# A change to a kernel

A Trainium2 kernel in raw Bass. Each change is traced through the code before it is run; then its result is given, and at the end why.

## The inputs

From the reference program:

~~~python
D_MODEL = 1024
BATCH = 1
SEQ = 512
DEPTH = 2
GRID_W = 64
CTX_LEN = 256
HEAD_DIM = 64
N_Q_HEADS = 8
N_KV_HEADS = 2
GQA_GROUP = N_Q_HEADS // N_KV_HEADS
ATTN_WIDTH = N_Q_HEADS * HEAD_DIM
KV_WIDTH = N_KV_HEADS * HEAD_DIM
CONV_GROUPS = 4
CONV_WIDTH = CONV_GROUPS * 64
CONV_K = 3
FOURIER_GROUPS = 4
FOURIER_GROUP_DIM = 64
FOURIER_WIDTH = FOURIER_GROUPS * FOURIER_GROUP_DIM
N_BRANCHES = 3
D_FF = 4 * D_MODEL
Q_BLOCK = 128
ROPE_THETA = 10000.0
ROPE_HALF = HEAD_DIM // 2
EPS = 1e-6
N_MOD = 6
OFF_B = 0
OFF_C = OFF_B + CONV_WIDTH
OFF_X = OFF_C + CONV_WIDTH
OFF_F = OFF_X + CONV_WIDTH
OFF_Q = OFF_F + FOURIER_WIDTH
OFF_K = OFF_Q + ATTN_WIDTH
OFF_V = OFF_K + KV_WIDTH
OFF_G = OFF_V + KV_WIDTH
IN_WIDTH = OFF_G + N_BRANCHES * D_MODEL
N_EVEN = (DEPTH + 1) // 2
N_ODD = DEPTH // 2
CONF_WIDTH = D_MODEL // 2
CONF_KERNEL = 31
LRU_WIDTH = D_MODEL // 2
LRU_HEADS = 8
LRU_HEAD_DIM = LRU_WIDTH // LRU_HEADS
LRU_CONV = 4
LRU_C = 8.0
AB_OUT = CONF_WIDTH + LRU_WIDTH
def setup_inputs(seed=0):
    out = dict(first_inputs(seed))
    for name, value in second_inputs(seed + 1).items():
        if name != "x":
            out[name + "_2"] = value
    return out
def setup_inputs(seed=0):
    import zlib
    import numpy as np
    out = dict(_drawn_inputs(seed))
    spreads = {}
    factors = {'ctx': 2.874,
     'g_q': 8.0,
     'g_k': 8.0,
     'conf_ln_b_2': 3.896,
     'lru_b_a_2': 22.341,
     'lru_b_x_2': 8.0}
    for name, (base, spread) in spreads.items():
        noise = np.random.default_rng([zlib.crc32(name.encode()), seed]).standard_normal(out[name].shape)
        drawn = base * np.exp(spread * noise) if base else spread * noise
        out[name] = __import__('jax').numpy.asarray(drawn.astype(out[name].dtype))
    for name, factor in factors.items():
        out[name] = (out[name] * factor).astype(out[name].dtype)
    return out
~~~

## The kernel

This version passes the check below. Parts that the changes do not touch are left out, as marked.

~~~python
from contextlib import ExitStack
import numpy as np
import concourse.bass as bass
from concourse import mybir
F32 = mybir.dt.float32
F32R = mybir.dt.float32r
ALU = mybir.AluOpType
ACT = mybir.ActivationFunctionType
AX_X = mybir.AxisListType.X
P = 128
D = 1024
KB = D // P
SEQ = 512
CTX = 256
DEPTH = 2
HEAD = 64
N_HEADS = 8
N_MOD = 6
FF = 4096
FF2 = 2816
EPS = 1e-6
R = 4
TILE = KB * P
LEAD = 3
FFN_GROUPS = ((0, 8), (8, 8), (16, 6))
FFN_TILES = sum(2 * n + KB for _, n in FFN_GROUPS)
KT_ALL = (SEQ + CTX) // P
Z_B, Z_C, Z_X, Z_F, Z_Q, Z_K = 0, 2, 4, 6, 8, 12
FIRST = 2 * KB
FIRST_IN_RING = {10: 0, 11: 1, 12: 2, 13: 3}
HALF_GROUPS = {(0, "ctx"): (0, 8, 16), (0, "main"): (1, 0, 0), (1, "main"): (1, 0, 0)}
MOD_STEPS = tuple((i, k, s) for i in range(N_MOD) for k in range(KB) for s in range(2 if i < 2 else 1))
MOD_AT = tuple(u for u in range(60) for _ in range(2 if u % 16 == 4 else 1))
MOD_BUFFERS = 3
assert len(MOD_STEPS) == len(MOD_AT)
def mod_last(i, k):
    return max(n for n, (a, b, _) in enumerate(MOD_STEPS) if (a, b) == (i, k))
SHIFT = 96
FRONT = (Z_F, Z_F + 1, Z_K, Z_Q, "dft", Z_Q + 1, "mix", Z_Q + 2, Z_Q + 3,
         Z_C, Z_X, Z_B, Z_C + 1, Z_X + 1, Z_B + 1, Z_K + 1)
HEAD_BLOCKS = (Z_K, Z_Q, Z_Q + 1, Z_Q + 2, Z_Q + 3)
M_ORDER = (6, 7, 0, 1, 2, 3, 4, 5)
CONF_WIDTH = 31
QK_ORDER = (0, 4, 1, 5, 2, 6, 3, 7)
WARM, WARM_MIXED, WARM_POST = (4, 2, 8), (0, 2, 11), (2, 2, 11)
PE_TAPS = tuple(range(1, 17))
# ... lines 47 to 52 stand in the diff
    return 2 if stream == "main" else 1
def fill_tiles(layer, stream):
    of, g0, n = HALF_GROUPS[layer, stream]
    out = []
    for i in range(16):
        out.append(("gate", i))
        for g in range(g0 + n * i // 16, g0 + n * (i + 1) // 16):
            out += [("mod", 2 * g), ("mod", 2 * g + 1)]
        if i % 4 == 3:
            out.append(("branch", i // 4))
    return out
def vector_columns():
    cols, at = {}, 0
    for name, n in (
        ("c", 8), ("c_ctx", 8), ("b_mod0", 48), ("b_mod1", 48),
        ("g1_0", 8), ("g1_1", 8), ("g2_0", 8), ("g2_1", 8),
        ("w_conv0", 6), ("w_conv1", 6), ("gq0", 1), ("gq1", 1), ("gk0", 1), ("gk1", 1),
        ("pre_mix0", 8), ("pre_mix1", 8), ("post_mix0", 8), ("post_mix1", 8),
        ("pre_ffn0", 8), ("pre_ffn1", 8), ("post_ffn0", 8), ("post_ffn1", 8),
        ("ab_b", 16), ("conf_w", 31 * 4), ("conf_b", 4), ("ln_g", 4), ("ln_b", 4),
        ("lru_w", 16), ("lru_b", 4), ("lru_ba", 4), ("lru_bx", 4), ("lru_lam", 4),
        ("ml_b", 16), ("ml_bg", 1), ("head_g", 8),
    ):
        cols[name] = (at, n)
        at += n
    return cols, at
VCOL, N_VCOL = vector_columns()
def plan():
    steps, at = [], 0
    def add(kind, n, layer=0, stream="main"):
        nonlocal at
        steps.append((kind, layer, stream, at))
        at += n
    def block(layer, stream):
        if (layer, stream) == (0, "main"):
            add("norm1", 0, layer, stream)
            add("roots", 0, 1, "ctx")
        add("front", 15 + mix_tiles(stream), layer, stream)
        add("attn", len(fill_tiles(layer, stream)), layer, stream)
        add("merge", 12, layer, stream)
        add("w_o", 8, layer, stream)
        if (layer, stream) == (0, "ctx"):
# ... lines 95 to 97 left out
    add("mod", FIRST)
    add("norm1", 0, 0, "ctx")
    block(0, "ctx")
    block(0, "main")
    add("kv_norm1", 2, 1, "main")
    block(1, "main")
# ... lines 104 to 117 left out
    return steps, at
def stream_tiles(w):
# ... lines 120 to 123 left out
    def dft():
# ... lines 125 to 127 left out
        for i, fn in enumerate((np.cos, np.sin)):
# ... lines 129 to 144 left out
    def fill(layer, stream):
        w_in, of = w["w_in"][layer], HALF_GROUPS[layer, stream][0]
        for kind, i in fill_tiles(layer, stream):
            if kind == "gate":
                cols(w_in, 14 * P + i % 2 * D + M_ORDER[i // 2] * P, 1)
            elif kind == "mod":
                part = w["w_mod"][of][i % 2 * 512:(i % 2 + 1) * 512, i // 2 * 256:(i // 2 + 1) * 256]
# ... lines 152 to 156 left out
    def lru_gates():
        t = np.zeros((P, 2, 4, P), np.float32)
        for i, name in enumerate(("lru_w_a_2", "lru_w_x_2")):
# ... lines 160 to 173 left out
    for kind, layer, stream, at in plan()[0]:
        assert at == len(out), (kind, at, len(out))
        if kind == "mod":
# ... lines 177 to 179 left out
        elif kind == "front":
            for block in FRONT:
                if block == "dft":
                    dft()
                elif block == "mix":
                    mix(SEQ if stream == "main" else CTX)
                else:
                    cols(w["w_in"][layer], block * P, 1)
        elif kind == "kv_norm1":
            cols(w["w_in"][layer], 12 * P, 2)
        elif kind == "attn":
# ... lines 191 to 287 left out
class Counts:
    def __init__(self):
        self.n, self.i, self.per, self.at = {}, None, {}, {}
    def now(self, sem, more=0):
        n = self.n.get(id(sem), 0) + more
        if self.i is not None and id(sem) in self.per:
# ... lines 294 to 296 left out
    def next(self, sem, n=1):
# ... lines 298 to 302 left out
    def leave(self, turns):
        for k, n in self.n.items():
            one = n - self.at.get(k, 0)
            assert one == self.per.get(k, 0), ("increments of one turn", one, self.per.get(k, 0))
            self.n[k] = self.at.get(k, 0) + turns * one
        self.i, self.per = None, {}
def build(nc, ws, vecs, mats, ropes, x_in, ctx_in, bv_in, out, upto=None):
    steps, n_tiles = plan()
    if upto is not None:
        n_tiles = steps[upto][3]
        steps = steps[:upto]
    with ExitStack() as stack:
        def sb(name, shape, dt=F32):
            return stack.enter_context(nc.sbuf_tensor(name, shape, dt))
        def sem(name):
            return stack.enter_context(nc.semaphore(name))
        raw = sb("raw", [P, R, TILE])
        w_hi = sb("w_hi", [P, R, TILE], F32R)
        w_lo = sb("w_lo", [P, R, TILE], F32R)
# ... lines 322 to 332 left out
        mod = sb("mod", [P, DEPTH, N_MOD * KB, 2])
# ... lines 334 to 385 left out
        w_hi_ready = sem("w_hi_ready")
        w_ready = sem("w_ready")
# ... lines 388 to 450 left out
        s_ln_rstd = sem("ln_rstd_ready")
        s_ln_spread = sem("ln_rstd_spread")
        s_ln = sem("ln_scaled")
        s_conf_hi = sem("conformer_upper")
        s_conf_lo = sem("conformer_lower")
        s_mix_sq = sem("mixed_squares_ready")
        s_mix_sum = sem("mixed_squares_added")
        s_h_sq = sem("residual_squares_ready")
        s_h_sum = sem("residual_squares_added")
        s_h_spread = sem("deferred_rstd_spread")
        s_h_rstd = sem("deferred_rstd_ready")
        s_scaled = sem("first_tiles_scaled")
        s_v_first = sem("first_values_ready")
        s_act = sem("activated")
        s_lam = sem("decay_ready")
        s_row = sem("gate_rows_ready")
        s_col = sem("gate_columns_ready")
        s_row_at = [sem(f"row_at_all_partitions{i}") for i in range(2)]
        s_gated = sem("numerator_gated")
        s_diag = sem("diagonal_ready")
        s_thr = sem("threshold_ready")
        s_normed = sem("head_normed")
        s_qk_hi = sem("qk_upper_ready")
        s_prod = sem("weights_ready")
        s_prod_hi = sem("weights_upper_ready")
        s_den = sem("denominator_ready")
        s_den_sq = sem("denominator_squared")
        s_total = sem("head_total_ready")
        s_acc = sem("squares_summed")
        s_rstd = sem("rstd_ready")
        s_rspread = sem("rstd_spread")
        s_first_in = [sem(f"first_mod_weights_loaded{t}") for t in range(FIRST)]
        s_first = sem("first_mod_weights_multiplied")
        s_first_rows = sem("first_mod_rows_copied")
        s_first_cols = sem("first_mod_columns_ready")
        s_xc_sq = sem("ctx_squares_ready")
        s_first_shift = sem("first_shift_ready")
        s_x_sq = sem("x_squares_ready")
        s_x_added = sem("x_squares_added")
        s_x_sum = sem("x_squares_summed")
        s_x_root = sem("x_roots_ready")
        s_mod_cols = sem("mod_columns_ready")
# ... lines 493 to 498 stand in the diff
            return SEQ if stream == "main" else CTX
        def x_of(stream):
            return x if stream == "main" else xc
        def first_row(i, half):
            return ring[:, 2 * i + half, :]
        def first_rows(i):
            return z[:, 8 + 2 * i:10 + 2 * i, :]
        def two_blocks(buf, b):
            return buf[:, b:b + 2, :].rearrange("p a b -> p (a b)")
        def first_tile(t):
            if t < R:
                return raw[:, t, :]
            if t < 2 * R:
                return two_blocks(x, 2 * (t - R))
            if t in FIRST_IN_RING:
                return raw[:, FIRST_IN_RING[t], :]
            return two_blocks(z, {8: 0, 9: 2, 14: 4, 15: 6}[t])
        def first_columns(i):
            return bank[2 + i][:, 0:2 * KB].rearrange("p (j s) -> p j s", s=2)
        bias_rows, bias_columns = scr[0:8, 1, 0:P], bank[2][:, 2 * KB:2 * KB + 8]
        xc_squares = z[:, 12:16, :].rearrange("p a b -> p (a b)")
        x_total = z[:, 0:2, CTX:]
        def x_square(k):
            return x_total if k == 0 else z[:, 2 + 2 * (k % 2):4 + 2 * (k % 2), CTX:]
        def summed(kind, layer, stream):
            return kind in ("roots", "norm2", "post_mix", "post_ffn") or (kind, layer) == ("pre_mix", 0)
        def first_roots(stream):
            return small[:, 56:60] if stream == "main" else small[:, 60:64]
        first_main = first_roots("main")
        CTX_BLOCKS = {**{56 + k: (k,) for k in range(6)}, 62: (6, 7)}
        CTX_LOWS = {**{57 + k: (k,) for k in range(5)}, 62: (5, 6), 63: (7,)}
        def ctx_normed(k):
            return z[:, k // 2 % 2, k % 2 * CTX:(k % 2 + 1) * CTX]
        def ctx_shift(k):
            return mod[:, 1, k:k + 1, 1:2].rearrange("p a b -> p (a b)")
        CTX_K, ctx_k_square = Z_B, z[:, Z_B + 1, :CTX]
        def summed_at(kind, layer, stream):
            return 0 if (kind, layer, stream) == ("roots", 0, "ctx") else 2
        root_cols, rstd_cols = small[:, 48:52], small[:, 52:56]
        def halves(ap):
            return ap.rearrange("p (g m) -> p g m", g=2)
        def by_parity(ap):
# ... lines 541 to 546 left out
        class Fill:
            def __init__(self, layer, stream, first, shares):
                self.first, self.T, self.layer, self.of = first, length(stream), layer, HALF_GROUPS[layer, stream][0]
                self.tiles = fill_tiles(layer, stream)
# ... lines 551 to 556 left out
                for t, (kind, i) in enumerate(self.tiles):
                    if kind != "mod" or i % 2 == 0:
                        self.job.append(len(self.reader))
                        for _ in range(4 if kind == "branch" else 1):
# ... lines 561 to 567 left out
                    if kind == "mod" and i % 2:
# ... lines 569 to 571 left out
                cost = {"gate": 8 * 3 * self.T, "branch": 8 * 3 * self.T, "mod": 8 * 256}
                total = sum(cost[kind] for kind, _ in self.tiles)
                self.ends, at = [0], 0
                for t, (kind, _) in enumerate(self.tiles):
                    for k in range(8):
                        at += cost[kind] / 8
                        while len(self.ends) < shares and at >= total * len(self.ends) / shares:
# ... lines 579 to 587 left out
        def shares(stream):
            return (5, 7) if stream == "main" else (3, 3)
        def fill_of(layer, stream, first):
            pro, per = shares(stream)
            return Fill(layer, stream, first, pro + per * N_HEADS)
        def branch_read(fl, pair_):
            t = fl.tiles.index(("branch", pair_))
            return fl.reader[fl.job[t] + 3][1]
        def rows_read(fl, half):
            t = fl.tiles.index(("mod", 2 * half))
            return fl.reader[fl.job[t]][1]
        def gate_read(fl, i):
            t = fl.tiles.index(("gate", i))
            return fl.reader[fl.job[t]][1]
        def fill_bank(h, i):
            job = 1 + 3 * h + (0 if h == 7 else i)
            return bank[2][:, :] if job % 2 else ring[:, 3, :]
        def turned_bank(h):
            return bank[2][:, :] if 3 * h % 2 else ring[:, 3, :]
        def head_root(n, w):
            return small[:, 8 * (n % 3):8 * (n % 3) + w]
        def head_rstd(n, w):
            return small[:, 24 + 8 * (n % 3):24 + 8 * (n % 3) + w]
        h_rstd = z[:, 10, :]
        def deferred(kind, layer):
            return 1 if kind == "ml_in" else 2 * layer
        scaled_before = (0, 2, 6)
        def projected(u):
            return scr[:, 0, :] if u == 0 else z[:, QK_ORDER[u - 1], :] if u < 9 else z[:, 15, :]
        def renormed(k):
            return z[:, (8, 9, 11)[k % 3], :]
        def first_raw(u):
            return z[:, 12 + u, :]
        def square_at(k, first, last=None):
            return scr[:, 2 if k == first else 3 if k == last else k % 2, :]
        def mod_weights(tile):
            b = 10 + 2 * (tile % MOD_BUFFERS)
            return z[:, b:b + 2, :].rearrange("p a b -> p (a b)")
        def mod_products(i, s):
            b = 2 + 2 * (2 * (i % 2) + s)
            return z[:, b:b + 2, :].rearrange("p a b -> p (a b)")
        def mod_sums(i):
# ... lines 630 to 635 stand in the diff
            turns = n // size
            turn[0] = None
            if first + turns * size + LEAD > n_tiles:
                turns -= 1
            if turns > 1:
                with eng.Fori(0, turns, 1) as i:
                    C.enter(i, per or {})
                    turn[0] = i
                    for u in range(size):
                        body(first + u, u, i * size)
                    C.leave(turns)
                turn[0] = None
            else:
                turns = 0
            for u in range(turns * size, n):
                body(first + u, u, 0)
        def at(ap, block, off):
            if isinstance(off, int):
                return ap[:, block, :]
            return ap[:, bass.ds(off + block, 1), :].rearrange("p o n -> p (o n)")
        @block.sync
        def _(sp):
            sp.dma_start(vec[:, :], vecs).then_inc(s_vec, 16)
            for t in range(FIRST):
                if t in FIRST_IN_RING:
                    sp.wait_ge(s_first, FIRST_IN_RING[t] + 1)
                sp.dma_start(first_tile(t), ws[t]).then_inc(s_first_in[t], 16)
                if t == R - 1:
                    sp.dma_start(mat[:, :], mats).then_inc(s_mat, 16)
                if t == 2 * R - 1:
                    sp.dma_start(xc[:, :, :], ctx_in.rearrange("(k p) t -> p k t", p=P)).then_inc(s_ctx, 16)
                    sp.dma_start(bias_rows, bv_in.rearrange("o (h p) -> (o h) p", p=P)).then_inc(s_bv, 16)
            for u, t in enumerate(FIRST_IN_RING):
                sp.wait_ge(s_first, t + 1)
                sp.dma_start(raw[:, u, :], ws[FIRST + u]).then_inc(loaded[u], 16)
            sp.dma_start(x[:, :, :], x_in.rearrange("(k p) t -> p k t", p=P)).then_inc(s_in, 16)
            def load(t, at_index, after):
                sp.wait_ge(w_ready, after)
                sp.dma_start(raw[:, t % R, :], at_index).then_inc(loaded[t % R], 16)
            def loads(a, b):
                with sp.Fori(0, (b - a) // R, 1) as i:
                    for u in range(R):
                        sp.wait_ge(w_ready, i * R + (a + u - R + 1))
                        sp.dma_start(raw[:, u, :], ws[bass.ds(i * R + (a + u), 1)].rearrange("o p n -> (o p) n"))\
                            .then_inc(loaded[u], 16)
            def mod_load(tile):
                if tile >= MOD_BUFFERS:
                    sp.wait_ge(s_mod_read, mod_last(*divmod(tile - MOD_BUFFERS, KB)) + 1)
                sp.dma_start(mod_weights(tile), ws[n_tiles + tile]).then_inc(s_mod_in[tile % MOD_BUFFERS], 16)
            mid = -(-ff_main // R) * R
            end = mid + 64
            loads(FIRST + R, mid)
            for t in range(mid, end):
                load(t, ws[t], t - R + 1)
                for tile in range(N_MOD * KB):
                    before = MOD_AT[mod_last(*divmod(tile - MOD_BUFFERS, KB))] if tile >= MOD_BUFFERS else -LEAD - R
                    if t == max(mid, ff_main + before + LEAD + R):
                        mod_load(tile)
            last = n_tiles // R * R
            loads(end, last)
            for t in range(last, n_tiles):
                load(t, ws[t], t - R + 1)
            for k in range(KB):
# ... lines 699 to 704 stand in the diff
            def split(c, off=0):
                t = c + LEAD
                if isinstance(off, int) and t >= n_tiles:
                    return
                act.wait_ge(loaded[t % R], off * (16 // R) + 16 * ((t - FIRST) // R + 1))
                act.wait_ge(tile_done, off + (t + 1))
                nc.scalar.activation(w_hi[:, t % R, :], raw[:, t % R, :], ACT.Copy).then_inc(w_hi_ready, 1)
            def done(c, off=0):
                act.wait_ge(tile_done, off + (c + 1 + R))
            def begun(at_tile):
                act.wait_ge(post, at_tile + R)
            def squares(src, n, T, residual=False):
                for k in range(n):
                    if residual:
                        act.wait_ge(s_x, C.next(s_x))
                    if k >= 2:
                        act.wait_ge(ss_ready, C.next(ss_ready))
                    nc.scalar.activation(scr[:, k % 2, :T], src(k), ACT.Square).then_inc(sq_ready, 1)
                act.wait_ge(ss_ready, C.next(ss_ready, min(n, 2)))
            def root(ps, T, count):
                nc.scalar.activation(scr[:, 2, :T], ps[:, :T], ACT.Sqrt, bias=eps[:, 0:1], scale=1.0 / count)\
                    .then_inc(root_ready, 1)
            def upper(n, src, dst, bias=None, then=None):
                for k in range(n):
                    if k == 4 and then:
                        then()
                    act.wait_ge(t_ready, C.next(t_ready))
                    if bias is None:
                        nc.scalar.activation(dst(k), src(k), ACT.Copy).then_inc(hi_ready, 1)
                    else:
                        nc.scalar.activation(dst(k), src(k), ACT.Identity, bias=bias(k)).then_inc(hi_ready, 1)
            def column_roots(T, cols=root_cols):
                n = T // P
                nc.scalar.activation(cols[:, 0:n].rearrange("p (a b) -> p a b", b=1), banks[:, 0:n, 0:1], ACT.Sqrt,
                                     bias=eps[:, 0:1], scale=1.0 / D).then_inc(root_ready, 1)
            def root_table():
                nc.scalar.activation(unused_root[:, :], eps[:, 0:1], ACT.Sqrt)
            def gain_norm(first, is_summed):
                begun(first)
                if is_summed:
                    act.wait_ge(ss_ready, C.next(ss_ready))
                else:
# ... lines 747 to 758 left out
            def col(name, i, off):
                at0 = VCOL[name][0] + i
                return vec[:, at0:at0 + 1] if isinstance(off, int) else vec[:, bass.ds(off + at0, 1)]
            def ab(first):
# ... lines 763 to 777 left out
                def lru_gates(c):
# ... lines 779 to 790 left out
                    act.sem_inc(post, 1)
# ... lines 792 to 815 left out
                def tap_tile(n):
                    split(first + n)
                    act.wait_ge(post, first + n + R)
                    act.sem_inc(post, 1)
# ... lines 820 to 936 left out
            def ml_in(first):
# ... lines 938 to 955 left out
                def parts(k):
                    upper(1, lambda _: renormed(k), lambda _: y_hi[:, k, :])
# ... lines 958 to 1075 left out
            def norm(layer, stream, first, part):
                T, src, s = length(stream), x_of(stream), int(stream == "ctx")
# ... lines 1078 to 1080 left out
                if (layer, stream, part) == (0, "ctx", 0):
# ... lines 1082 to 1087 left out
                upper(KB, lambda k: scr[:, k % 4, :T], lambda k: h_hi[:, k, :T],
                      lambda k: mod[:, layer, part * KB + k, s:s + 1],
                      (lambda: split(first - LEAD + 2)) if (layer, stream, part) == (0, "ctx", 0) else None)
            def first_mod(first):
# ... lines 1092 to 1100 left out
                column_roots(CTX, first_roots("ctx"))
# ... lines 1102 to 1146 left out
            def front(layer, stream, first):
                T, nf = length(stream), mix_tiles(stream)
                def z_tile(c, block):
                    split(c)
                    done(c)
                    nc.scalar.activation(z[:, block, :T], ring[:, c % R, :T], ACT.Copy).then_inc(evac, 1)
# ... lines 1153 to 1189 left out
            def attention(layer, stream, first):
# ... lines 1191 to 1194 left out
                def fill(i):
                    for t, k in fl.share(i):
# ... lines 1197 to 1210 left out
                        elif kind == "mod" and n % 2:
# ... lines 1212 to 1309 left out
            def ff(layer, stream, first):
# ... lines 1311 to 1321 left out
                for u in range(64):
                    body(first + u, u, 0)
                    for k in CTX_BLOCKS.get(u, ()):
                        if k == 0:
                            done(first + 55)
                        upper(1, lambda _: ctx_normed(k), lambda _: h_hi[:, k, :CTX], lambda _: ctx_shift(k))
# ... lines 1328 to 1339 left out
            def kv_tail():
                head_roots(0, CTX, C.now(ss_ready))
                v_upper("ctx")
                C.next(ss_ready)
            act.sem_inc(w_hi_ready, FIRST)
# ... lines 1345 to 1352 left out
            for n, (kind, layer, stream, first) in enumerate(steps):
                if kind == "mod":
# ... lines 1355 to 1366 left out
                elif kind == "attn":
# ... lines 1368 to 1391 left out
        @block.tensor
        def _(pe):
# ... lines 1394 to 1398 left out
            def ready(c, off=0):
                pe.wait_ge(w_ready, off + (c + 1))
                pe.wait_ge(post, off + (c + 1))
            def w(c, k, n=P):
                return w_hi[:, c % R, k * n:(k + 1) * n], w_lo[:, c % R, k * n:(k + 1) * n]
            def product(c, T, a_hi, a_lo, blocks=range(KB), o=None, last=True, first_k=0, before=None):
                o = ring[:, c % R, :T] if o is None else o
                for n, k in enumerate(blocks):
# ... lines 1407 to 1426 left out
            def keep_warm(first, n):
                pe.wait_ge(post, first + 2)
                for _ in range(n):
# ... lines 1430 to 1529 left out
            def kv_tail(first):
# ... lines 1531 to 1536 left out
                v_turned("ctx", first + R)
                C.next(lo_ready)
            def front(layer, stream, first):
# ... lines 1540 to 1566 left out
                for parity in range(2):
                    at0 = parity * 2 * nkt
                    c = first + 6 + at0 // per
                    if at0 % per == 0:
                        ready(c)
                    for fb in range(2):
                        for idx in range(2 * nkt):
# ... lines 1574 to 1576 left out
                            m = three(bank[fb][:, parity * half:(parity + 1) * half], y_hi[:, b, a], y_lo[:, b, a],
                                      *w(c, at0 % per + idx, half), idx == 0, idx == 2 * nkt - 1)
# ... lines 1579 to 1604 left out
            def attention(layer, stream, first):
# ... lines 1606 to 1622 left out
                def fill(i):
                    for t, k in fl.share(i):
                        (kind, n), c, job = fl.tiles[t], first + t, fl.job[t]
                        if k == 0:
                            pe.wait_ge(w_ready, c + 1)
# ... lines 1628 to 1641 left out
                        else:
                            if (n % 2, k) == (0, 0):
                                bank_free(job)
                            weights = (w_hi, w_lo)[k % 2][:, c % R, k // 2 * 256:(k // 2 + 1) * 256]
# ... lines 1646 to 1756 left out
            def merge(stream, first):
# ... lines 1758 to 1765 left out
                for j in range(4):
                    c = first + KB + j
                    ready(c)
                    for i, o in enumerate((ring[:, c % R, :T], bank[j][:, :T])):
# ... lines 1770 to 1820 left out
            def ab(first):
# ... lines 1822 to 1842 left out
                for b in range(4):
                    pe.wait_ge(s_ci_lo, b + 1)
                    for n, back in enumerate(PE_TAPS):
# ... lines 1846 to 1918 left out
            def four_abreast(first):
                k0 = C.now(lo_ready)
                C.next(lo_ready, KB)
                def block(u, k):
# ... lines 1923 to 1928 left out
                for k in range(KB - 2):
                    pe.wait_ge(lo_ready, k0 + k + 1)
                    for u in range(4):
                        block(u, k)
                pe.wait_ge(lo_ready, k0 + KB)
                for u in range(4):
                    block(u, KB - 2)
                    block(u, KB - 1)
# ... lines 1937 to 1975 left out
            def mlstm(first):
# ... lines 1977 to 1986 left out
                def fill(h, steps):
                    for s in steps:
                        t, k = 2 * h + s // 8, s % 8
                        c, gate = first + t, t % 2 or h == 7
                        if k == 0:
                            pe.wait_ge(w_ready, c + 1)
# ... lines 1993 to 2105 left out
            pe.sem_inc(tile_done, FIRST + R)
            for kind, layer, stream, first in steps:
                if kind == "mod":
# ... lines 2109 to 2117 left out
                    last_norm(first, ring[:, 0, :] if layer else bank[0])
                elif kind in ("norm2", "pre_mix"):
                    column_norm(first, length(stream), 1 if kind == "norm2" else FF_SQUARES, bank[0], stream == "ctx")
                elif kind == "post_mix":
                    mixed_norm(layer, first)
                elif kind == "front":
                    front(layer, stream, first)
                elif kind == "kv_norm1":
                    kv_norm1(first)
                elif kind == "attn":
                    attention(layer, stream, first)
                elif kind == "merge":
                    merge(stream, first)
                elif kind == "w_o":
                    w_o(length(stream), first)
                elif kind == "ab":
                    ab(first)
                elif kind == "mix_out":
                    for c in range(first + (2 if layer else 4), first + KB):
                        ready(c)
                        product(c, SEQ, y_hi, y_lo)
                elif kind == "ffn":
                    ffn(layer, first)
                elif kind == "ml_in":
                    ml_in(first)
                elif kind == "mlstm":
                    mlstm(first)
                elif kind == "ff":
                    ff(layer, stream, first)
        @block.vector
        def _(dve):
            C = Counts()
            def step(ins, sem=dve_own):
                ins.then_inc(sem, 1)
                dve.wait_ge(sem, C.next(sem))
            def issue(ins, sem=dve_own):
                ins.then_inc(sem, 1)
                return C.next(sem)
            def posted():
                dve.sem_inc(post, 1)
                C.next(post)
            def done(c, off=0):
# ... lines 2160 to 2168 stand in the diff
                nc.vector.tensor_tensor(w_lo[:, u, :], raw[:, u, :], f(w_hi[:, u, :]), ALU.subtract).then_inc(w_ready, 1)
            def lower(n, src, dst, hi, bias=None, before=None):
                if before:
                    before(0)
                for k in range(n):
                    if before and k + 1 < n:
                        before(k + 1)
                    dve.wait_ge(hi_ready, C.next(hi_ready))
                    step(nc.vector.scalar_tensor_tensor(dst(k), src(k), bias(k) if bias else 0.0, f(hi(k)),
                                                   ALU.add, ALU.subtract), lo_ready)
            def both(src, hi, lo):
                step(nc.vector.tensor_copy(hi, src))
                step(nc.vector.tensor_tensor(lo, src, f(hi), ALU.subtract), lo_ready)
            def norm(layer, stream, part):
                T, src, s = length(stream), x_of(stream), int(stream == "ctx")
                normed_parts(T, src, lambda k: gain[:, layer, part // 3, s, k:k + 1],
                             lambda k: mod[:, layer, part * KB + k, s:s + 1], None if part else first_main if (layer, stream) == (0, "main") else first_roots(stream),
                             None if part or (layer, stream) != (0, "ctx") else first_shift)
            def column_rstd(T, kept=None, between=None):
                if kept is None:
                    dve.wait_ge(root_ready, C.next(root_ready))
                elif kept is first_main:
                    dve.wait_ge(s_x_spread, 1)
                    return
                else:
                    dve.wait_ge(root_ready, C.now(root_ready))
                roots = root_cols if kept is None else kept
                nc.vector.reciprocal(rstd_cols[:, :T // P], roots[:, :T // P]).then_inc(s_rstd, 1)
                C.next(s_rstd)
                if between:
                    between()
                dve.wait_ge(s_rspread, C.next(s_rspread))
            def first_shift(k):
                if k == 2:
                    first_row_copied(0)
                    lower_w(FIRST - LEAD)
                    first_added(0)
                    dve.sem_inc(s_first_shift, 1)
                    lower_w(FIRST - LEAD + 1)
                if k == 7:
                    lower_w(FIRST - LEAD + 2)
            def normed_parts(T, src, gain_of, shift_of=None, kept=None, shift_made=None):
# ... lines 2211 to 2214 left out
                for k in range(KB + lag):
# ... lines 2216 to 2225 left out
                    if k >= lag:
                        n = k - lag
                        dve.wait_ge(hi_ready, C.next(hi_ready))
                        nc.vector.scalar_tensor_tensor(h_lo[:, n, :T], scr[:, n % 4, :T], shift_of(n) if shift_of else 0.0,
                                                       f(h_hi[:, n, :T]), ALU.add, ALU.subtract).then_inc(lo_ready, 1)
# ... lines 2231 to 2240 left out
            def squares_done():
                dve.sem_inc(s_acc, 1)
            def xc_square_sum():
                dve.wait_ge(s_xc_sq, KB)
                n = 2 * SEQ
                while n >= CTX:
# ... lines 2247 to 2253 left out
            def first_added(i):
                dve.wait_ge(s_first_cols, 2 - i)
                bias = vec[:, VCOL["b_mod0"][0] + i * KB:VCOL["b_mod0"][0] + (i + 1) * KB]
                step(nc.vector.tensor_tensor(mod[:, 0, i * KB:(i + 1) * KB, :], first_columns(i),
                                             bias.rearrange("p (j o) -> p j o", o=1).to_broadcast([P, KB, 2]), ALU.add))
            def x_add(h):
# ... lines 2260 to 2264 left out
                else:
                    dve.wait_ge(s_x_sq, 1)
                    dve.sem_inc(s_x_added, 1)
                nc.vector.tensor_tensor(x_total, x_total, x_square(h), ALU.add).then_inc(s_x_added, 1)
            def gains(layer, half, conditions=2):
                sc, g = (3 * half + 1) * KB, VCOL[f"g{half + 1}_{layer}"][0]
                for s in range(conditions):
                    step(nc.vector.scalar_tensor_tensor(gain[:, layer, half, s, :], mod[:, layer, sc:sc + KB, s],
# ... lines 2273 to 2277 left out
            def v_lower(stream):
# ... lines 2279 to 2281 left out
                step(nc.vector.tensor_tensor(v_lo[:, kt:kt + T // P, :, 0:HEAD].rearrange("p k g d -> p (k g) d"),
                                             bank[3][:, :T].rearrange("p (k d) -> p k d", d=HEAD),
                                             f(v_hi[:, kt:kt + T // P, :, 0:HEAD].rearrange("p k g d -> p (k g) d")),
                                             ALU.subtract), lo_ready)
# ... lines 2286 to 2289 left out
            def head_normed(n, T, main, block=None):
                b = z[:, HEAD_BLOCKS[n] if block is None else block, :T]
# ... lines 2292 to 2298 left out
            def key_parts(stream, block=Z_K):
# ... lines 2300 to 2302 left out
                step(nc.vector.tensor_copy(y_hi[:, 0, :T], z[:, block, :T]))
                step(nc.vector.tensor_tensor(y_lo[:, 0, :T], z[:, block, :T], f(y_hi[:, 0, :T]), ALU.subtract))
# ... lines 2305 to 2309 left out
            def kv_norm1(first):
                lower_w(first)
                normed_parts(SEQ, x, lambda k: gain[:, 1, 0, 0, k:k + 1], lambda k: mod[:, 1, k:k + 1, 0:1].rearrange("p a b -> p (a b)"))
# ... lines 2313 to 2315 left out
            def kv_tail():
                head_rstds(0, CTX)
                v_lower("ctx")
                head_normed(0, CTX, False, CTX_K)
                key_parts("ctx", CTX_K)
            def front(layer, stream, first):
                T, nf, main = length(stream), mix_tiles(stream), stream == "main"
                for fb in range(2):
# ... lines 2324 to 2326 left out
                    step(nc.vector.tensor_tensor(z[:, Z_C + fb, T // 2:T], early, late, ALU.subtract))
# ... lines 2328 to 2333 left out
                for tt in range(T // P):
                    dve.wait_ge(hi_ready, C.next(hi_ready))
                    step(nc.vector.tensor_tensor(y_lo[:, 4 + tt, :], bank[tt][:, :], f(y_hi[:, 4 + tt, :]),
                                                 ALU.subtract), lo_ready)
# ... lines 2338 to 2343 left out
                for fb in range(2):
                    dve.wait_ge(hi_ready, C.next(hi_ready))
                    step(nc.vector.tensor_tensor(by_parity(y_lo[:, 2 + fb, :T]), halves(bank[fb][:, :T]),
                                                 by_parity(f(y_hi[:, 2 + fb, :T])), ALU.subtract), lo_ready)
# ... lines 2348 to 2375 left out
                dve.sem_inc(s_free, 1)
# ... lines 2377 to 2390 left out
            def query_parts(h, T):
# ... lines 2392 to 2395 left out
                nc.vector.tensor_tensor(y_lo[0:HEAD, slot, :T], z[s, Z_Q + b, :T], f(y_hi[s, slot, :T]),
                                        ALU.subtract).then_inc(s_q, 1)
                C.next(s_q, 2)
            def attention(layer, stream, first):
# ... lines 2400 to 2424 left out
                def columns(half, job):
                    dve.wait_ge(s_mod_cols, C.next(s_mod_cols))
                    b0 = VCOL[f"b_mod{fl.of}"][0] + 2 * half
                    step(nc.vector.tensor_tensor(mod[:, fl.of, 2 * half:2 * half + 2, :],
# ... lines 2429 to 2431 left out
                    if half in (7, 19):
                        gains(fl.of, half // 12)
# ... lines 2434 to 2440 left out
                def parts():
# ... lines 2442 to 2446 left out
                    nc.vector.tensor_tensor(y_lo[:, b, :T], src, f(y_hi[:, b, :T]), ALU.subtract).then_inc(s_p, 1)
# ... lines 2448 to 2462 left out
                for h in range(N_HEADS):
# ... lines 2464 to 2488 left out
                    if h == N_HEADS - 2:
                        dve.sem_inc(post, len(fl.tiles) - R + 1)
# ... lines 2491 to 2503 left out
                dve.sem_inc(post, R - 1 if main else len(fl.tiles))
# ... lines 2505 to 2509 left out
            def merge(stream, first):
# ... lines 2511 to 2523 left out
                def low(m):
                    dve.wait_ge(hi_ready, C.next(hi_ready))
                    issue(nc.vector.scalar_tensor_tensor(h_lo[:, m, :T], z[:, m, :T], 0.5, f(h_hi[:, m, :T]), ALU.mult,
                                                         ALU.subtract), lo_ready)
# ... lines 2528 to 2531 left out
                dve.sem_inc(s_free, 1)
# ... lines 2533 to 2544 left out
            def residual(c, m, off, m_off, layer, stream, part):
                T, xs, s = length(stream), x_of(stream), int(stream == "ctx")
                done(c, off)
                g = part * KB + m
                g = mod[:, layer, g, s:s + 1] if isinstance(m_off, int) else \
                    mod[:, layer, bass.ds(m_off + g, 1), s:s + 1].rearrange("p o n -> p (o n)")
# ... lines 2551 to 2562 left out
            def ff(layer, stream, first):
                T = length(stream)
                def mod_step(u):
# ... lines 2566 to 2581 left out
                    if u == 50:
                        dve.wait_ge(root_ready, C.now(root_ready))
                        nc.vector.reciprocal(rstd_cols[:, :CTX // P], first_roots("ctx")[:, :CTX // P]).then_inc(s_rstd, 1)
# ... lines 2585 to 2598 left out
                def ctx_low(k):
                    dve.wait_ge(hi_ready, C.next(hi_ready))
                    issue(nc.vector.scalar_tensor_tensor(h_lo[:, k, :CTX], ctx_normed(k), ctx_shift(k), f(h_hi[:, k, :CTX]),
                                                         ALU.add, ALU.subtract), lo_ready)
                def mod_added(i):
                    dve.wait_ge(s_chunk_sum, i + 1)
                    b0, n = VCOL["b_mod1"][0] + i * KB, 2 if i < 2 else 1
                    step(nc.vector.tensor_tensor(mod[:, 1, i * KB:(i + 1) * KB, 0:n], mod_sums(i)[:, :, 0:n],
# ... lines 2607 to 2610 left out
                def body(c, u, off, between=None):
# ... lines 2612 to 2615 left out
                    if m < KB:
# ... lines 2617 to 2619 left out
                        step(nc.vector.tensor_tensor(y_lo[:, m, :T], z[:, m % 2, :T], f(y_hi[:, m, :T]),
                                                ALU.subtract), post)
# ... lines 2622 to 2663 left out
            def ab(first):
# ... lines 2665 to 2680 left out
                def recurrent_lower(b):
                    dve.wait_ge(s_rec_hi, b + 1)
                    nc.vector.tensor_tensor(y_lo[:, 4 + b, :], xv[:, b, :], f(y_hi[:, 4 + b, :]), ALU.subtract)\
# ... lines 2684 to 2688 left out
                def conv_input_lower(b):
                    dve.wait_ge(s_ci_hi, b + 1)
                    nc.vector.tensor_tensor(cin_lo[:, b, PAD:], z[:, b, :], f(cin_hi[:, b, PAD:]), ALU.subtract)\
# ... lines 2692 to 2727 left out
                def lru_lower(b):
                    dve.wait_ge(s_lru_hi, b + 1)
                    nc.vector.tensor_tensor(y_lo[:, 4 + b, :], xv[:, b, :], f(y_hi[:, 4 + b, :]), ALU.subtract)\
# ... lines 2731 to 2816 left out
                for b in range(5):
# ... lines 2818 to 2821 left out
                    if b:
                        dve.wait_ge(s_conf_hi, b)
                        nc.vector.tensor_tensor(y_lo[:, b - 1, :], z[:, 3 + b, :], f(y_hi[:, b - 1, :]), ALU.subtract)\
                            .then_inc(s_conf_lo, 1)
                C.next(post, AB_TILES)
            def residual_parts(i, first, mixed, gain):
                column_rstd(SEQ, between=lambda: lower_w(first))
                for k in range(KB + 2):
# ... lines 2830 to 2832 left out
                    if 1 <= k <= KB:
                        dve.wait_ge(hi_ready, C.next(hi_ready))
                        nc.vector.scalar_tensor_tensor(h_lo[:, k - 1, :], x[:, k - 1, :], v(gain, k - 1),
                                                       f(h_hi[:, k - 1, :]), ALU.mult, ALU.subtract).then_inc(lo_ready, 1)
# ... lines 2837 to 2850 left out
            def ffn(layer, first):
# ... lines 2852 to 2863 left out
                def gated(m, up, last):
# ... lines 2865 to 2869 left out
                    step(nc.vector.tensor_tensor(y_lo[:, m, :], t, f(y_hi[:, m, :]), ALU.subtract), last)
# ... lines 2871 to 2898 left out
            def query_key_parts(h):
# ... lines 2900 to 2902 left out
                issue(nc.vector.tensor_tensor(kv[0:HEAD, b + 1, :], z[s, h // 2, :], f(kv[s, b, :]), ALU.subtract), s_q)
                issue(nc.vector.scalar_tensor_tensor(kv[other, b + 2, :], z[s, 4 + h // 2, :], HEAD ** -0.5,
                                                     f(kv[s, b + 2, :]), ALU.mult, ALU.subtract), s_q)
# ... lines 2906 to 2912 left out
            def ml_in(first):
# ... lines 2914 to 2935 left out
                def low(k):
                    dve.wait_ge(hi_ready, C.next(hi_ready))
                    issue(nc.vector.tensor_tensor(y_lo[:, k, :], renormed(k), f(y_hi[:, k, :]), ALU.subtract), lo_ready)
# ... lines 2939 to 2970 left out
            def gate_rows_made():
# ... lines 2972 to 2974 left out
                step(nc.vector.scalar_tensor_tensor(scr[0:8, 2, :], low[:, 0, :], 0.0, low[:, 1, :],
                                                    ALU.min, ALU.subtract))
                step(nc.vector.tensor_tensor_scan(run, scr[0:8, 2, :], scr[0:8, 3, :], 0.0, ALU.add, ALU.add))
                step(nc.vector.tensor_tensor(xv[0:8, 3, :], g, run, ALU.subtract))
                step(nc.vector.tensor_tensor_scan(scr[0:8, 2, :], scr[0:8, 3, :], xv[0:8, 3, :], 0.0, ALU.add, ALU.max))
                step(nc.vector.tensor_scalar(row[0], scr[0:8, 2, :], -1.0, None, ALU.mult))
                step(nc.vector.scalar_tensor_tensor(row[1], scr[0:8, 2, :], -1.0, run, ALU.mult, ALU.subtract))
                dve.sem_inc(s_row, 1)
            def mlstm(first):
# ... lines 2984 to 2993 left out
                def lower_part(h, n):
# ... lines 2995 to 2997 left out
                    issue(nc.vector.tensor_tensor(kv[:, b + 1, j], scr[:, 2 + k % 2, j], f(kv[:, b, j]), ALU.subtract), s_p)
# ... lines 2999 to 3012 left out
                def v_lower(h):
                    dve.wait_ge(hi_ready, C.next(hi_ready))
                    issue(nc.vector.tensor_tensor(v_parts(h_lo, h), turned_bank(h).rearrange("p (t d) -> p t d", d=P),
                                                  f(v_parts(h_hi, h)), ALU.subtract), s_fill_read)
# ... lines 3017 to 3059 left out
                dve.sem_inc(post, 15)
# ... lines 3061 to 3063 left out
                for n in range(1, N_HEADS + 1):
# ... lines 3065 to 3067 left out
                    issue(nc.vector.tensor_tensor(y_lo[:, n - 1, :], head_out(n - 1), f(y_hi[:, n - 1, :]),
                                                  ALU.subtract), lo_ready)
                    if n == 3:
                        rstds(N_HEADS - 2, N_HEADS)
            dve.sem_inc(post, FIRST + R)
            C.next(post, FIRST + R)
            dve.sem_inc(w_ready, FIRST)
# ... lines 3075 to 3112 left out
            for kind, layer, stream, first in steps:
                if kind == "mod":
# ... lines 3115 to 3118 left out
                elif kind == "norm1" and (layer, stream) == (0, "ctx"):
                    dve.wait_ge(root_ready, C.next(root_ready))
                    norm(0, "ctx", 0)
# ... lines 3122 to 3126 left out
                elif kind == "norm2":
                    if stream == "ctx":
# ... lines 3129 to 3135 left out
                elif kind == "attn":
# ... lines 3137 to 3157 left out
def arrays_of(inputs):
    w = {k: np.asarray(a) for k, a in inputs.items()}
    mats, ropes = shape_tables()
    return {
        "ws": stream_tiles(w), "vecs": vector_table(w), "mats": mats, "ropes": ropes,
        "x_t": np.ascontiguousarray(w["x"][0].T), "ctx_t": np.ascontiguousarray(w["ctx"][0].T),
# ... lines 3164 to 3175 left out
~~~

## The check

Each version is built for the chip and then run in the instruction-level simulator with its race detector on. The run must end, and the outputs must be finite and agree with the reference within bounds. A version can fail by a data race, a semaphore race, a deadlock, NaN or inf, wrong values, a read of memory that it has not written, or a refusal by the build. The simulator fills memory that was never written with NaN and refuses most reads of bytes that still belong to an earlier tile. The race detector takes semaphore waits and drains, with what follows from them, as order. Queue order serves between TensorE's matmuls and transposes, except in the row-tile case below; on another engine it does not order a compute instruction's write after an earlier compute instruction's read, whatever the distance. It also counts as data races, when nothing orders them, two engines on one PSUM bank and 32-partition quadrant, reads included; two matmuls from different row tiles of one tiling mode into one bank and quadrant; and two Pool instructions in which different Q7 cores both read or both write the same 16 partitions, the cores being counted from each operand's start partition. A wait on an engine's compute instruction covers its earlier compute instructions. Most reads of SBUF or PSUM bytes last written under another tensor's name are refused, padding included.

## Change 1, to the kernel above

~~~diff
--- before.py
+++ after.py
@@ -47,6 +47,7 @@
 DVE_TAPS = (0,) + tuple(range(17, CONF_WIDTH))
 PAD = 16
 FF_SQUARES = 7
+POOL_MODS = (1,)
 AB_GATE_TILE = (5, 7, 10, 12)
 AB_LRU, AB_GELU, AB_TAPS, AB_TILES = 8, 13, 17, 25
 def mix_tiles(stream):
@@ -493,6 +494,7 @@
         s_mod_in = [sem(f"mod_weights_loaded{i}") for i in range(MOD_BUFFERS)]
         s_mod_read = sem("mod_weights_used")
         s_chunk_sum = sem("mod_products_summed")
+        s_pool_low = sem("w_lo_ready_by_pool")
         s_out = sem("stored")
         block = stack.enter_context(nc.Block())
         def length(stream):
@@ -630,6 +632,8 @@
             return bank[2 + i % 2][:, 0:2 * KB].rearrange("p (j s) -> p j s", s=2)
         def summed_after(u):
             return [i for i in range(N_MOD) if u == MOD_AT[mod_last(i, KB - 1)] + 2]
+        pool_tiles = [at0 + n for kind, layer, stream, at0 in steps if (kind, layer, stream) == ("attn", 0, "ctx")
+                      for n, (of, i) in enumerate(fill_tiles(layer, stream)) if of == "mod" and i % 2 in POOL_MODS]
         ff_main = next(at0 for kind, layer, stream, at0 in steps if (kind, layer, stream) == ("ff", 0, "main"))
         turn = [None]
         def grouped(eng, n, first, body, C, per=None, size=R):
@@ -699,6 +703,12 @@
                 sp.wait_ge(s_x, 3 * KB + k + 1)
                 sp.dma_start(out[k * P:(k + 1) * P, :], x[:, k, :]).then_inc(s_out, 16)
             sp.wait_ge(s_out, 16 * KB)
+        @block.gpsimd
+        def _(pool):
+            for n, t in enumerate(pool_tiles):
+                pool.wait_ge(w_hi_ready, t + 1)
+                nc.gpsimd.tensor_tensor(w_lo[:, t % R, :], raw[:, t % R, :], w_hi[:, t % R, :].bitcast(F32), ALU.subtract)\
+                    .then_inc(s_pool_low, 1)
         @block.scalar
         def _(act):
             C = Counts()
@@ -2160,9 +2170,17 @@
                 dve.wait_ge(tile_done, off + (c + 1 + R))
             def f(ap):
                 return ap.bitcast(F32)
+            pool_read = [0]
             def lower_w(c, off=0):
                 t = c + LEAD
                 if isinstance(off, int) and t >= n_tiles:
+                    return
+                while pool_read[0] < len(pool_tiles) and pool_tiles[pool_read[0]] < t:
+                    dve.wait_ge(w_ready, pool_tiles[pool_read[0]])
+                    pool_read[0] += 1
+                    dve.wait_ge(s_pool_low, pool_read[0])
+                    dve.sem_inc(w_ready, 1)
+                if t in pool_tiles:
                     return
                 u = t % R
                 dve.wait_ge(w_hi_ready, off + (t + 1))
~~~

### Trace

1. The diff, hunk by hunk.
 - `POOL_MODS = (1,)`: a module constant that selects odd mod tiles.
 - `s_pool_low`: one new semaphore.
 - `pool_tiles`: absolute indices of odd `mod` tiles in the step ("attn", 0, "ctx").
 - A new `@block.gpsimd` body: for each such tile it waits on `w_hi_ready`, subtracts into `w_lo[:, t % R, :]`, and increments `s_pool_low`.
 - `lower_w` on the vector engine: skips those tiles, and at a later call passes their completion on through `dve.sem_inc(w_ready, 1)`.
 - No PSUM and no new tensor is involved.

2. Which tiles? `HALF_GROUPS[(0, "ctx")]` is (0, 8, 16), so each i in 0..15 emits gate i and then one g = 8+i, giving `("mod", 2g)` and `("mod", 2g+1)`. A branch follows at i = 3, 7, 11 and 15. The list has 16+32+4 = 52 entries. The odd mods sit at offsets 2, 5, 8, 11, then 15, 18, 21, 24, then 28, 31, 34, 37, then 41, 44, 47, 50: 16 tiles. In the comprehension the name `of` holds the kind, so `of == "mod"` is the right test. `steps` holds one such attention step, and the indices ascend.

3. Are the operands legal for the Pool engine? `w_lo`, `raw` and `w_hi` are SBUF tensors of 128 partitions, and one slot is TILE = 1024 elements. No PSUM is touched, which the Trainium skill's PSUM page forbids for this engine. The instruction is an fp32 `tensor_tensor` with the same output dtype and the same bitcast input as the vector form `raw[:, u, :], f(w_hi[:, u, :]), ALU.subtract`. The skill's GPSIMD page lists `tensor_tensor` with an fp32 add as measured there; a subtract is an ordinary elementwise op of that kind. The values are the same difference, written into the F32R tensor. All three operands start at partition 0, so each Q7 core keeps its own 16 partitions.

4. Are the Pool's reads ordered after their writers? Let F be the attention's first tile and p = F+2. ACT's `split` waits `loaded[t % R]` and `tile_done` ≥ t+1, writes `w_hi`, and increments `w_hi_ready`. That semaphore starts at FIRST, so value p+1 means that tile p is split. The Pool waits `w_hi_ready, t + 1`, and through ACT's own waits it also follows the DMA into `raw`. This was also the only semaphore on which the vector subtract waited. The read side closes there.

5. Is the Pool's write to `w_lo[p % 4]` ordered after PE's reads of tile p-4? `tile_done` starts at FIRST+R = FIRST+4, so `tile_done` ≥ p+1 means that tile p-4 is finished. ACT takes that wait before its copy, and the Pool follows the copy. The earlier vector write of p-4 precedes PE's read through `w_ready`, so it is ordered too.

6. What overwrites after the Pool?
 - SP reloads `raw` for p+4 only after `w_ready` ≥ p+1.
 - ACT rewrites `w_hi` for p+4 after `tile_done` ≥ p+5, hence after PE finished p.
 - PE began p after `pe.wait_ge(w_ready, c + 1)`.
 - The next vector write to that `w_lo` slot follows ACT's split of p+4.

 All of these rest on the (p+1)th increment of `w_ready` coming after the Pool, which the next step examines.

7. The increment itself. At the call with t = p, `t in pool_tiles` returns with nothing emitted. At the call with t = p+1, `pool_tiles[pool_read[0]] < t` holds: the vector engine waits `w_ready` ≥ p (FIRST plus the p-FIRST lowered tiles), then `s_pool_low` ≥ 1, then increments to p+1. The subtract for p+1 raises it to p+2.
 - Middle trip, offset 24: `pool_read` goes from 7 to 8, the wait is `s_pool_low` ≥ 8, and 24 is the eighth tile.
 - Last trip, offset 50: the call for the branch at 51 waits for 16.

 No tile is left unreported, and the total per tile stays 1.

8. Is this a semaphore race? The `sem_inc` runs on the sequencer and could otherwise overtake the pending subtract of p-1. The explicit wait `dve.wait_ge(w_ready, pool_tiles[pool_read[0]])` requires that subtract's completion first. The subtract of p+1 is issued after the `sem_inc`. So each value of `w_ready` comes from one particular increment. `s_pool_low` has one producer and one waiter; a Pool instruction that ran early would only raise the count sooner, each wait needs its n-th tile, and a wait on an engine's compute instruction covers its earlier compute instructions.

9. Two Pool instructions close together: offsets 2 and 5 lie three apart, so they use different slots. Offsets 11 and 15 share a slot; tile 15 waits for tile 11's PE completion (step 5), which follows the Pool's semaphore. This closes without relying on Pool program order.

10. Can the late report deadlock? The report for p moves from call c = p-3 to call c = p-2. At that call the vector engine performs the pool waits before it waits for `w_hi_ready` of p+1. The Pool needs only the split of p, which needs tile p-4 done. So the release itself does not depend on tile p-1 or p.

11. Could the vector engine reach call p-2 only after a result that PE issues after tile p? Filler is cut into 3+3*8 = 27 shares. At T = 256 the costs are 6144 for a gate or branch and 2048 for a mod. The total is 16*6144 + 32*2048 + 4*6144 = 188416, or about 6978 per share. Every pool tile p has a gate at p-2 and an even mod at p-1. From the gate's start to the odd mod's start is 8192, which exceeds a share by 1214, while one k step is at most 768. So tile p never starts in the same share as p-2. If the vector engine makes its calls with the share of the tile, the report is at least one share early. For offset 2 the call is c = F+0, in the first share. The vector body of `attention` that places `lower_w` is left out, so the exact position is not printed. No printed line makes a cycle.

12. Do other `lower_w` callers misbehave? Loops with a register offset use c values before or after the pool range. Before it, no pool index is below t; after it, `pool_read` is already 16. Offset 2 is skipped by the call c = F-1, and the attention's first call picks it up. `n_tiles` is beyond the range.

13. What did the removed subtract also order? The vector engine's wait on `w_hi_ready` p+1 is now reached through `s_pool_low` one call later. Also, `w_ready` p+1 formerly covered vector instructions issued up to the subtract of p, and now covers those up to p-1 with certainty. An incidental dependence on that would be a data race. The printed dependences use their own semaphores: `hi_ready`/`lo_ready`, `s_p`, `s_q`, `s_mod_cols`, and `bank_free(job)` for PE's mod job. None printed leans on the lost edge, though the omitted body leaves some risk.

14. Weighing. The riskiest new access is the Pool's write of `w_lo[:, t % R, :]`. It is closed before by `pool.wait_ge(w_hi_ready, t + 1)` with ACT's `tile_done` wait, and after by `dve.wait_ge(s_pool_low, pool_read[0])` ahead of the increment of `w_ready`. Counts, values and slots agree. The remaining doubt is a cycle or a lost incidental edge in omitted lines. The forecast is a pass.

Verdict before the run: it passes the check (chance of passing: 79 in 100).

### Result

The version passed the check. It also gave the right result on a Trainium2 chip.

## Why change 1 passed

A near version failed with a semaphore race:

~~~text
SemaphoreRace: DVE (I-19793) increments semaphore 110:w_ready from 40 to 41 and is not ordered after SP (I-25596)'s wait for it >= 40, which can be met by DVE (I-19791) (incremented it to 40) and also by this update: on hardware the wait may pass after either.
~~~

From that version to this one:

~~~diff
--- before.py
+++ after.py
@@ -2177,4 +2177,5 @@
                     return
                 while pool_read[0] < len(pool_tiles) and pool_tiles[pool_read[0]] < t:
+                    dve.wait_ge(w_ready, pool_tiles[pool_read[0]])
                     pool_read[0] += 1
                     dve.wait_ge(s_pool_low, pool_read[0])
~~~

The riskiest place is the handover of `w_ready` in `lower_w`. The vector engine now raises that semaphore in two ways: by a subtract on completion, and by a bare `dve.sem_inc(w_ready, 1)` on the Pool's behalf. The Trainium skill's PSUM page states the rule: a sequencer-only instruction waits only for earlier ones to be dispatched, so its increment can precede the completion of an engine instruction still in flight.

The near version's message shows this. With FIRST = 16 and a ctx front of 15 + 1 tiles, attention starts at tile 32 and the odd mods are 34, 37, 40 and so on. I-19791 takes `w_ready` to 40, which is likely tile 39's subtract; I-19793, from 40 to 41, is likely the `sem_inc` for Pool tile 40. Without an order between them, SP's wait for 40, which its load rule `i * R + (a + u - R + 1)` makes the wait for tile 43, could be met by either.

The added `dve.wait_ge(w_ready, pool_tiles[pool_read[0]])` waits for exactly 40 there, so tile 39's subtract has completed first. `dve.wait_ge(s_pool_low, pool_read[0])` then puts the Pool's write before the report. The result also held on the chip.

The trace in hindsight. Step 8 decided it: it named the `sem_inc` overtaking the pending subtract and the wait that stops it, and the near version's message confirms that. The recount agrees: 16 Pool tiles, a cost of 188416 over 27 shares, and w_ready = p before each report. Step 11 rested on the omitted `attention` body for where `lower_w` is called, and step 13 on omitted bodies for lost incidental order. The pass settles both doubts for this kernel in the simulator, and the chip run gave the right result.

To carry over. When an engine takes over part of another's counted work and the count is passed on by a bare `sem_inc`, check that the incrementing engine first waits for the other engine's completion and, unless the bare `sem_inc` is ordered after every wait on that semaphore that does not count it, that a wait for its own preceding engine-attached increment of that semaphore, or an explicit drain of that engine, also comes before the `sem_inc`.
